# A change to a kernel

A Trainium2 kernel in Tile. Each change is traced through the code before it is run; then its result is given, and at the end why.

## The inputs

From the reference program:

~~~python
D_MODEL = 1024
BATCH = 1
SEQ = 2048
DEPTH = 1
DEC_BATCH = 8
DEC_SEQ = 1
PAST_LEN = 16384
PAGE_SIZE = 128
MIX_W = D_MODEL
GROUP_W = MIX_W // 2
RET_HEADS = 4
RET_DK = GROUP_W // RET_HEADS
RET_DV = GROUP_W // RET_HEADS
HG_HEADS = 4
HG_DK = GROUP_W // HG_HEADS
HG_DV = GROUP_W // HG_HEADS
N_IN_COLS = 8 * GROUP_W
CHUNK = 64
ROPE_BASE = 10000.0
NORM_EPS = 1e-6
kernel_name = "retention_hgrn2_parallel_heads_step"
_drawn_inputs = setup_inputs
def setup_inputs(seed: int = 0) -> dict:
    key = jax.random.key(seed)
    ks = jax.random.split(key, 12)
    f32 = jnp.float32
    return {
        "x_prompt": jax.random.normal(ks[0], (BATCH, SEQ, D_MODEL), f32),
        "x_sample": jax.random.normal(ks[1], (DEC_BATCH, DEC_SEQ, D_MODEL), f32),
        "state_ret": 0.3 * jax.random.normal(ks[2], (DEPTH, DEC_BATCH, RET_HEADS, RET_DK, RET_DV), f32),
        "state_hgrn": 0.3 * jax.random.normal(ks[3], (DEPTH, DEC_BATCH, HG_HEADS, HG_DK, HG_DV), f32),
        "norm_g": 1.0 + 0.01 * jax.random.normal(ks[4], (DEPTH, D_MODEL), f32),
        "w_in": jax.random.normal(ks[5], (DEPTH, D_MODEL, N_IN_COLS), f32) * D_MODEL ** -0.5,
        "ret_norm_g": 1.0 + 0.01 * jax.random.normal(ks[6], (DEPTH, GROUP_W), f32),
        "hg_norm_g": 1.0 + 0.01 * jax.random.normal(ks[7], (DEPTH, GROUP_W), f32),
        "hg_lb": 0.5 * jax.random.normal(ks[8], (DEPTH + 1, GROUP_W), f32),
        "w_out": jax.random.normal(ks[9], (DEPTH, 2 * GROUP_W, D_MODEL), f32) * (2 * GROUP_W) ** -0.5 * 0.5,
        "final_norm_g": 1.0 + 0.01 * jax.random.normal(ks[10], (D_MODEL,), f32),
    }
def setup_inputs(seed=0):
    import zlib
    import numpy as np
    out = dict(_drawn_inputs(seed))
    spreads = {}
    factors = {'norm_g': 11.37, 'ret_norm_g': 63.413, 'hg_norm_g': 62.221, 'final_norm_g': 33.311}
    for name, (base, spread) in spreads.items():
        noise = np.random.default_rng([zlib.crc32(name.encode()), seed]).standard_normal(out[name].shape)
        drawn = base * np.exp(spread * noise) if base else spread * noise
        out[name] = __import__('jax').numpy.asarray(drawn.astype(out[name].dtype))
    for name, factor in factors.items():
        out[name] = (out[name] * factor).astype(out[name].dtype)
    return out
~~~

## The kernel

This version passes the check below. Parts that the changes do not touch are left out, as marked.

~~~python
from contextlib import ExitStack
import numpy as np
import concourse.bass as bass
import concourse.tile as tile
from concourse import mybir
from concourse._compat import with_exitstack
from concourse.masks import make_identity
F32 = mybir.dt.float32
F32R = mybir.dt.float32r
U8 = mybir.dt.uint8
AF = mybir.ActivationFunctionType
ALU = mybir.AluOpType
PSUM = bass.MemoryType.PSUM
DRAM = bass.MemoryType.DRAM
P = 128
D = 1024
KT = D // P
T = 2048
HALF = T // 2
NB = 8
NH = 4
CH = HALF // P
GW = 512
EPS = 1e-6
KSCALE = P ** -0.5
GAMMA = [1.0 - 2.0 ** (-5 - h) for h in range(NH)]
LEVELS = [1, 2, 4, 8, 16, 32, 64]
SMALL = [1, 2, 4, 8, 16]
PACK = dict(gk=4, gkd=4, epsg=4, ng=8, hg_lb=8, id32=32, xs_t=64, lmask=16 * len(SMALL), causal=P)
PACK_AT = {n: sum(list(PACK.values())[:i]) for i, n in enumerate(PACK)}
PACK_W = sum(PACK.values())
# ... lines 32 to 34 left out
def step_kernel(ctx, tc, a, out):
# ... lines 36 to 38 left out
    sm = ctx.enter_context(tc.tile_pool(name="sm", bufs=2))
    xp = ctx.enter_context(tc.tile_pool(name="xp", bufs=1))
    wp = ctx.enter_context(tc.tile_pool(name="wp", bufs=3))
    rawp = ctx.enter_context(tc.tile_pool(name="rawp", bufs=6))
    edge = ctx.enter_context(tc.tile_pool(name="edge", bufs=1, side="right"))
    edge.tile([P, 120], F32, name="edge")
    ps_pj = ctx.enter_context(tc.tile_pool(name="ps_pj", bufs=2, space=PSUM))
# ... lines 46 to 52 left out
    vg_dram = [
        [[dr.tile([CH, P, GW], F32, tag=f"{x}{n}{ty}", name=f"{x}{n}{ty}") for ty in range(2)] for n in range(2)]
        for x in ("v_dram", "qg_dram", "kg_dram")
    ]
    qt_dram = dr.tile([2 * CH, P, GW], F32, tag="qt_dram", name="qt_dram")
# ... lines 58 to 60 left out
    w_sums_dram = [
        {op: dr.tile([P, 4, GW], F32, tag=f"ws{n}{op}", name=f"ws{n}{op}") for op in ("T1", "T2", "T3", "T4")}
# ... lines 63 to 92 left out
    const.tile([P, 104], F32, name="fill")
    dq, dk, df = (const.tile([P, 8, NB], F32, name=f"d{n}") for n in "qkf")
    def rsqrt_mean(dst, src, n, eps):
        pool.tensor_scalar(dst, src, 1.0 / n, eps, op0=ALU.mult, op1=ALU.add)
        pool.tensor_tensor(dst, dst, mhalf[: dst.shape[0], : dst.shape[1]], op=ALU.pow)
    def hi_lo(h, l, src):
        act.activation(h, src, AF.Copy)
        dve.tensor_tensor(l, src, h.bitcast(F32), op=ALU.subtract)
    def split(r, name):
        h = wp.tile([P, D], F32R, tag="wh", name=name + "h")
# ... lines 103 to 105 left out
    def behind(f):
        last = {}
        for i in reversed(nc.cur_bb.bb.instructions):
            if i.engine in (dve.engine, act.engine, sp.engine) and i.engine not in last:
                last[i.engine] = i
                if len(last) == 3:
                    break
        with ExitStack() as es:
            for i in last.values():
                es.enter_context(tc.issue_after(i))
            f()
    order = [(half, h) for half in range(2) for h in range(NH)]
    want = [g * NH + h for half, h in order for g in (HF, HQ)]
# ... lines 119 to 121 left out
    def w_load():
        if len(w_ready) < len(want):
            n, j = len(w_ready), want[len(w_ready)]
            if n >= 2 * NH:
                hl = tuple(wp.tile([P, D], F32R, tag="w" + t, name=f"w{n}_{t}") for t in "hl")
                for t, x in zip(hl, w_kept):
# ... lines 128 to 130 left out
            r = rawp.tile([P, D], F32, tag="raw", name=f"wr{n}")
            sp.dma_start(r, a["w_in"][j])
            w_ready.append(split(r, f"w{n}_"))
            for t, x in zip(w_ready[-1], w_kept):
                w_stores.append((x[n], t))
    def w_next(j):
        n = w_used[0]
        assert want[n] == j
        while len(w_ready) <= n:
            w_load()
        w_used[0] += 1
        while w_stores:
# ... lines 143 to 151 left out
        r = rawp.tile([P, 2, 512], F32, tag="raw", name=f"xr{blk}{kp}")
# ... lines 153 to 163 left out
    N_V = len(V_ORDER)
    vctx = ExitStack()
    vq = vctx.enter_context(tc.tile_pool(name="vq", bufs=1))
# ... lines 167 to 173 left out
    for n, op in enumerate(("B21", "B11")):
# ... lines 175 to 178 left out
    for op in ("T2", "T3", "T1", "B22", "T4"):
# ... lines 180 to 186 left out
    def bank(shape, name, at=None):
        if at is not None:
            return ((ps_pj, ps_lv)[at]).tile(shape, F32, tag=("pj", "lv")[at], name=name)
# ... lines 190 to 193 left out
    def tok_load(i):
        p = TOK[i]
        xr[i] = [rawp.tile([P, 4, 2 * P], F32, tag="raw", name=f"xr{i}{j}") for j in range(2)]
        for j, r in enumerate(xr[i]):
            src = a_dram[p] if spooled(i) else a["x_t"][p]
            sp.dma_start(r, src[:, 4 * j : 4 * j + 4])
        if spooled(i):
            sraw[i] = [rawp.tile([P, 2, 4, P], F32, tag="raw", name=f"S{n}_{i}") for n in range(2)]
            for n, r in enumerate(sraw[i]):
# ... lines 203 to 207 left out
    def slot(i):
        return (i - sum(same(n) for n in range(i + 1))) % 2
    def stats(i):
        p = V_ORDER[i]
        ms = sm.tile([P, 4], F32, tag="ms", name=f"ms{p}")
# ... lines 213 to 219 left out
        rsqrt_mean(rs_all[:, 2 * p : 2 * p + 2], ms[:, 0:2], D, EPS)
    spread_to = {}
    dgs = {}
    def spread_dg(i):
        t = vq.tile([P, GW], F32, tag="rk", name=f"dg{i}")
        dgs[i] = [t[:, :P], t[:, P : 2 * P]]
        for dg, c in zip(dgs[i], (2 * TOK[i], 2 * TOK[i] + 1)):
            dve.tensor_scalar(dg, ident, rs_all[:, c : c + 1], None, op0=ALU.mult)
    def spread(i):
        pt = ps_tr.tile([P, 2, P], F32, tag="tr", name=f"prs{i}")
        for j, dg in enumerate(dgs[i]):
# ... lines 231 to 235 left out
    def tok_ops(i):
        r0, r1 = xr[i]
        for j, r in enumerate((r0, r1)):
# ... lines 239 to 253 left out
        ta, tb = (rawp.tile([P, 2, 4, P], F32, tag="raw", name=f"S{n}_{i}") for n in range(2))
# ... lines 255 to 260 left out
        for n, t in enumerate(sraw[i]):
            sp.dma_start(s_dram[TOK[i]][n], t)
    sraw = {}
    def s_split(i, m):
        hl = split(sraw[i][m].rearrange("p s k t -> p (s k t)"), f"s{i}{m}")
        for n, op in enumerate((("S2", "S3"), ("S1", "S4"))[m]):
# ... lines 267 to 275 left out
    def v_out(n, c, ty, src):
        half, cc = divmod(c, CH)
        sp.dma_start(vg_dram[n][half][ty][cc], src)
    PRODUCTS = [("A11", "B11"), ("A12", "B21"), ("S2", "T2"), ("S3", "T3"), ("S1", "T1"), ("S4", "B22"), ("A22", "T4")]
    def three(ps, x, w, first, last, more=False):
        for n, (xx, ww) in enumerate(((x[0], w[0]), (x[0], w[1]), (x[1], w[0]))):
            pe.matmul(
                ps, xx, ww, start=(first and n == 0), stop=(last and n == 2), skip_group_check=more
            )
    CHAIN = [("A11", "B11", "a"), ("A12", "B21", "b"), ("S2", "T2", "a"), ("S1", "T1", "c"),
             ("S3", "T3", "a"), ("S4", "B22", "c"), ("A22", "T4", "a")]
    def turn(dst, src, cs, name):
        x = src.rearrange("p (h two d) -> p h two d", two=2, d=64)
        y = dst.rearrange("p (h two d) -> p h two d", two=2, d=64)
        t1, t2 = (vq.tile([P, GW], F32, tag="xn", name=f"t{n}{name}", bufs=2) for n in range(2))
# ... lines 291 to 296 left out
        dve.tensor_tensor(
            t1[:np_].rearrange("p (h d) -> p h d", d=64), src.rearrange("p (h d) -> p h d", d=64), c, op=ALU.mult
# ... lines 299 to 301 left out
        dve.tensor_tensor(dst, t1[:np_], t2[:np_], op=ALU.add)
# ... lines 303 to 306 left out
    def v_pair(i, after):
        n_set = i // N_V
        ca = 2 * TOK[i]
        box, banks = {}, {}
        def keep(tag, ps):
            box[tag] = vq.tile([P, GW], F32, tag="u2" if tag == "u2" else "s1", name=f"{tag}_{i}")
            act.activation(box[tag], ps, AF.Copy)
        def emit(c, ty, ps, plus):
            key = n_set == 2 and ty == 0
            if key:
# ... lines 317 to 321 left out
            src = o if plus else ps
            if plus == "p5":
                act.activation(o, ps, AF.Copy)
                dve.tensor_tensor(o, o, box[plus], op=ALU.add)
            elif plus:
                dve.tensor_tensor(o, ps, box[plus], op=ALU.add)
            elif not n_set:
                act.activation(o, ps, AF.Copy)
            if n_set and ty:
                sg = box[plus] if plus else o
                act.activation(sg, src, AF.Sigmoid)
                dve.tensor_tensor(o, src, sg, op=ALU.mult)
            elif n_set:
                turn(o, src, rot[i][:, c - ca], f"{i}{c}")
            if n_set == 1 and ty == 0:
                q_wait.append((c, o))
            elif not key:
                v_out(n_set, c, ty, o)
        for n, (x, w, b) in enumerate(CHAIN):
# ... lines 341 to 375 left out
    def tok_load0(i, k0):
        tag = {0: "s1", 4: "u2", 2: "rv", 6: "vo"}[k0]
        r = vq.tile([P, GW], F32, tag=tag, name=f"x0r{i}{k0}", bufs=3 if tag == "vo" else 1)
        x0r[i, k0] = r.rearrange("p (k t) -> p k t", k=2)
        sp.dma_start(x0r[i, k0], a["x_t"][V_ORDER[i], :, k0 : k0 + 2])
# ... lines 381 to 405 left out
    def w_sums(r0, r1):
# ... lines 407 to 410 left out
        return ("T2", r1[:, 1]), ("T3", r0[:, 1]), ("T1", r0[:, 0]), ("T4", r1[:, 0])
# ... lines 412 to 417 left out
            wr[kk] = rawp.tile([P, 2, GW], F32, tag="raw", name=f"wgr{n}{kk}")
# ... lines 419 to 428 left out
    def wg_decode_out(n):
        t, u = (vq.tile([NB, GW], F32, tag="vo", name=f"gd{n}{ty}", bufs=3) for ty in range(2))
        for ty, x in enumerate((t, u)):
# ... lines 432 to 437 left out
        hd = NH * (n - 1)
        sp.dma_start(dg_dram[hd : hd + NH].rearrange("u b d -> b u d"), u.rearrange("b (u d) -> b u d", d=P))
# ... lines 440 to 451 left out
    def wg_fetch(m, op):
        wg_raw[op] = []
        g_sums = w_sums_dram[m]
        if op not in g_sums:
            k0, c0 = 4 * (int(op[1]) - 1), GW * (int(op[2]) - 1)
        for n in range(2):
# ... lines 458 to 461 left out
            else:
                r = rawp.tile([P, 2, GW], F32, tag="raw", name=f"wg{m}{op}{n}")
                kk = slice(k0 + 2 * n, k0 + 2 * n + 2)
                sp.dma_start(r, a[f"w_{m}"][kk, :, c0 : c0 + GW].rearrange("k p n -> p k n"))
            wg_raw[op].append(r)
    def wg_split(op):
        h, l = Bop[op]
        for n, r in enumerate(wg_raw[op]):
            kk = slice(2 * n, 2 * n + 2)
            hi_lo(h[:, kk], l[:, kk], r)
    def decode_inputs():
        msd = sm.tile([NB, 2], F32, tag="msd", name="msd")
# ... lines 474 to 478 left out
        rsqrt_mean(rsd[:, 1:2], msd[:, 0:1], D, EPS)
        pool.tensor_scalar(rsd[:, 0:1], rsd[:, 1:2], KSCALE, None, op0=ALU.mult)
    def four(ps, x, w, first, last):
        for j in range(4):
            pe.matmul(ps[32 * j : 32 * j + x.shape[1]], x, w[:, j * 256 : j * 256 + 256], start=first, stop=last)
# ... lines 484 to 496 left out
    dgd = sm.tile([NB, NB], F32, tag="dgd", name="dgd", bufs=1)
    def decode_dg():
        dve.tensor_scalar(dgd, ident[:NB, :NB], rsd[:, 1:2], None, op0=ALU.mult)
    def decode_spread():
        pt = ps_tr.tile([P, NB], F32, tag="tr", name="prsd")
        pe.matmul(pt, ones[:NB, :], dgd, start=True, stop=True)
        rb = sm.tile([P, NB], F32, tag="rbd", name="rbd", bufs=1)
# ... lines 504 to 513 left out
    def plain_k(i, ps, c, ty, k, first, last):
        three(ps, av(i, f"A{c + 1}{k // 4 + 1}", k % 4), wv(f"B{k // 4 + 1}{ty + 1}", k % 4), first, last)
# ... lines 516 to 587 left out
    def r_begin():
        for x, tag in (("kT", "zl0"), ("rA", "zh1"), ("rS", "zl1")):
            zz[x] = abp.tile([P, GW], F32, tag=tag, name=x)
    heads = [slice(h * P, (h + 1) * P) for h in range(NH)]
    def r_load(c, x):
        rb_of[c, x] = vq.tile([P, GW], F32, tag="r" + x, name=f"r{x}{c}")
        src = qt_dram[c] if x == "q" else vg_dram["vg".index(x)][c // CH]["vg".index(x)][c % CH]
        sp.dma_start(rb_of[c, x], src)
    def r_flip(c):
        pt = ps_tr.tile([P, 4, P], F32, tag="tr", name=f"pkt{c}")
        for h, cc in enumerate(heads):
            pe.transpose(pt[:, h], rk[c][:, cc], ident)
        act.activation(zz["kT"], pt.rearrange("p a b -> p (a b)"), AF.Copy)
        for h, cc in enumerate(heads):
            act.activation(rk[c][:, cc], rk[c][:, cc], AF.Copy, scale=gkd[:, h : h + 1])
    def r_score(c):
        pa = ps_o.tile([P, 4, P], F32, tag="o", name=f"par{c}")
        for h, cc in enumerate(heads):
            pe.matmul(pa[:, h], zz["kT"][:, cc], rb_of[c, "q"][:, cc], start=True, stop=True)
        for h, cc in enumerate(heads):
            dve.scalar_tensor_tensor(zz["rA"][:, cc], pa[:, h], gk[:, h : h + 1], causal, op0=ALU.mult, op1=ALU.mult)
    def r_update(c):
        pu = ps_o.tile([P, 4, P], F32, tag="o", name=f"pur{c}")
        for h, cc in enumerate(heads):
            pe.matmul(pu[:, h], rk[c][:, cc], rb_of[c, "v"][:, cc], start=True, stop=True)
        rb_of[c, "u"] = pu
    def r_out(c):
        po = ps_o.tile([P, 4, P], F32, tag="o", name=f"por{c}")
        for h, cc in enumerate(heads):
# ... lines 617 to 620 left out
        for h, cc in enumerate(heads):
# ... lines 622 to 626 left out
        ms = sm.tile([P, 4], F32, tag="oms", name=f"omr{c}")
        for h, cc in enumerate(heads):
# ... lines 629 to 631 left out
        for h, cc in enumerate(heads):
# ... lines 633 to 636 left out
    def r_turn(c):
        o = rb_of[c, "o"]
        pt = ps_tr.tile([P, 4, P], F32, tag="tr", name=f"potr{c}")
        for h, cc in enumerate(heads):
            pe.transpose(pt[:, h], o[:, cc], ident)
        for h, cc in enumerate(heads):
# ... lines 643 to 646 left out
    def r_last():
        sf = vq.tile([P, GW], F32, tag="vo", name="sf", bufs=3)
        for h, cc in enumerate(heads):
# ... lines 650 to 653 left out
    def r_steps(p):
        ca, cb = 2 * p, 2 * p - 1
        cb = min(cb, 2 * N_V - 1)
        at = {}
        def put(n, *f):
            at.setdefault(n, []).extend(f)
# ... lines 660 to 673 left out
        return at
    n_tok = len(TOK)
    SPLIT_AT = 3
    for i in range(2, n_tok):
        after = {n: [] for n in range(7)}
# ... lines 679 to 702 left out
        if i + 2 < n_tok and not same(i + 2):
            at = 5 if i % N_V > 2 and i < 2 * N_V else 2
            if same(i + 1):
                at = 6
            after[at] += [lambda i=i: tok_load(i + 2)]
# ... lines 708 to 714 left out
        if m < 3:
# ... lines 716 to 718 left out
            if j == 7:
                after[0] += [lambda m=m: wg_decode_out(m)]
                for n, (_, op, _) in enumerate(CHAIN):
                    after[n] = [lambda m=m, op=op: wg_fetch(m, op)] + after[n]
        if i >= N_V - 1 and j in (7, 0) and i < n_tok - 1:
            for n, (_, op, _) in enumerate(CHAIN):
# ... lines 725 to 735 left out
    pools = {}
    def scan_pools():
        vctx.close()
        pools["ep"] = ectx.enter_context(tc.tile_pool(name="ep", bufs=1, side="right"))
        pools["vp"] = ctx.enter_context(tc.tile_pool(name="vp", bufs=12))
        pools["tp"] = ctx.enter_context(tc.tile_pool(name="tp", bufs=4))
        up = pools["up"] = rctx.enter_context(tc.tile_pool(name="up", bufs=1))
        pools["A"] = up.tile([P, CH, P], F32, tag="Ah", name="Ah")
        dve.memset(pools["A"], 0.0)
        pools["S"] = [up.tile([P, P], F32, tag=f"S{u}", name=f"S{u}") for u in range(NH)]
# ... lines 746 to 749 left out
    def seg_steps(w, half, seg, name, evac):
        t0, n, blk, b0 = seg
        box = {}
        def step(part):
            if part == 0:
                box["ps"] = ps_pj.tile([P, n], F32, tag="pj", name=f"pj{name}_{t0}")
# ... lines 756 to 758 left out
            ps = box["ps"]
            for k in range(part * 2, part * 2 + 2):
                kk = slice(k * P, (k + 1) * P)
                for i, (ww, x) in enumerate(((wh, xh), (wh, xl), (wl, xh))):
# ... lines 763 to 766 left out
        return [(n / 400, lambda p=p: step(p)) for p in range(4)] + [(0, lambda: evac(t0, n, box["ps"]))]
    def w_load_ahead():
        while len(w_ready) < min(w_used[0] + AHEAD, len(want)):
            w_load()
    def sub_steps(half, j, name, evac, seg_list=None):
        box = []
        def w():
            if not box:
                box.append(w_next(j))
            return box[0]
        return [seg_steps(w, half, seg, name, evac) for seg in SEGS[half]]
    def values(n, half, ty, h, g):
        v = pools["vp"].tile([P, 4, P], F32, tag="v", name=f"v{n}{half}{ty}{h}{g}")
        sp.dma_start(v, vg_dram[n][half][ty][4 * g : 4 * g + 4, :, h * P : (h + 1) * P].rearrange("c t d -> t c d"))
        return v
    def hgrn_proj(half, h):
        name = f"h{half}{h}"
        u = {}
        def alloc():
            if not u:
                for x, n, b in (("f", HALF + NB, 1), ("k", HALF + NB, 2), ("q", HALF + NB, 1), ("qt", HALF, 2)):
                    u[x] = pools["ep"].tile([P, n], F32, tag=f"u{x}", name=f"{x}{name}", bufs=b)
            return u
        def evac_f(t0, n, ps):
            f, k = alloc()["f"], u["k"]
            tt = slice(t0, t0 + n)
            xr = pools["tp"].tile([P, 512], F32, tag="tmp", name=f"fx{name}{t0}")
            sg = pools["tp"].tile([P, 512], F32, tag="tmp", name=f"fs{name}{t0}")
            act.activation(sg[:, :n], ps, AF.Sigmoid)
            act.activation(xr[:, :n], ps, AF.Sigmoid, scale=-1.0)
            act.activation(f[:, tt], sg[:, :n], AF.Identity, scale=lb1[:, h : h + 1], bias=lb[:, h : h + 1])
            act.activation(k[:, tt], xr[:, :n], AF.Copy, scale=lb1[:, h : h + 1])
        def evac_q(t0, n, ps):
            f, q, qt = (alloc()[x] for x in ("f", "q", "qt"))
            tt = slice(t0, t0 + n)
            sg = pools["tp"].tile([P, 512], F32, tag="tmp", name=f"qs{name}{t0}")
            act.activation(sg[:, :n], ps, AF.Sigmoid)
            dve.tensor_tensor(q[:, tt], ps, sg[:, :n], op=ALU.mult)
            m = min(t0 + n, HALF)
            dve.tensor_tensor(qt[:, t0:m], q[:, t0:m], f[:, t0:m], op=ALU.mult)
        steps = [
            sub_steps(half, HF * NH + h, "f" + name, evac_f),
# ... lines 809 to 817 stand in the diff
                c = 4 * g + j
                pe.transpose(pt[:, j], kT[:, c * P : (c + 1) * P], ident)
# ... lines 820 to 841 stand in the diff
            ms = sm.tile([P, 4], F32, tag="oms", name=f"oms{name}{g}")
            for j in range(4):
                jk = pools["tp"].tile([P, P], F32, tag="jk", name=f"jk{name}{g}{j}", bufs=1)
                act.activation(jk, po[:, j], AF.Square, accum_out=ms[:, j : j + 1])
            rs = sm.tile([P, 4], F32, tag="ors", name=f"ors{name}{g}")
            rsqrt_mean(rs, ms, P, eps)
            ob[g] = pools["tp"].tile([P, 4, P], F32, tag="ob", name=f"ob{name}{g}", bufs=2)
            for j in range(4):
                dve.scalar_tensor_tensor(
                    ob[g][:, j], po[:, j], rs[:, j : j + 1], gcol(4 * g + j), op0=ALU.mult, op1=ALU.mult
                )
        def tr(g):
            pt = ps_tr.tile([P, 4, P], F32, tag="tr", name=f"pot{name}{g}")
            for j in range(4):
                pe.transpose(pt[:, j], ob[g][:, j], ident)
            ot = pools["tp"].tile([P, 512], F32, tag="ot", name=f"ot{name}{g}", bufs=2)
            act.activation(ot, pt.rearrange("p a b -> p (a b)"), AF.Copy, scale=ng[:, hd : hd + 1])
            pool.dma_start(
                o_dram[hd, :, half * HALF + g * 512 : half * HALF + (g + 1) * 512], ot
            )
        return dict(k0=lambda: kt(0), k1=lambda: kt(1), u0=lambda: uu(0), u1=lambda: uu(1),
                    o0=lambda: oo(0), o1=lambda: oo(1), t0=lambda: tr(0), t1=lambda: tr(1))
# ... lines 864 to 868 left out
    def keep_state(half, hd, name):
        if half == 0:
            return None
        old = sm.tile([P, P], F32, tag="old", name=f"old{name}", bufs=1)
        dve.tensor_copy(old, pools["S"][hd - NH])
        return old
    def hgrn_rec(half, h, u):
        name = f"h{half}{h}"
        hd = NH + h
        f, k, q, qt = u["f"], u["k"], u["q"], u["qt"]
        A = pools["A"]
        box = {}
        vcol, gcol = (lambda c, n=n: box[n, c // 4][:, c % 4] for n in "vg")
        def load():
            for g in range(2):
                box["v", g], box["g", g] = values(0, half, 1, h, g), values(2, half, 1, h, g)
        def views(b):
            return (
                qt.rearrange("p (n two b) -> p n two b", two=2, b=b),
                k[:, :HALF].rearrange("p (n two b) -> p n two b", two=2, b=b),
            )
        def spans(li):
            if li == 0:
                return f[:, :HALF]
            at = HALF - (HALF >> (li - 1))
            return box["fp"][:, at : at + (HALF >> li)]
        def products():
            box["fp"] = pools["ep"].tile([P, HALF], F32, tag="fp", name=f"fp{name}")
# ... lines 897 to 902 stand in the diff
            nb = HALF // (2 * b)
            two = spans(li).rearrange("p (n two) -> p n two", two=2)
            dve.tensor_tensor(
                kv[:, :, 0, :], kv[:, :, 0, :], two[:, :, 1:2].to_broadcast([P, nb, b]), op=ALU.mult
            )
            dve.tensor_tensor(
                qv[:, :, 1, :], qv[:, :, 1, :], two[:, :, 0:1].to_broadcast([P, nb, b]), op=ALU.mult
            )
        def keep(li):
            b = LEVELS[li]
            ss = pools["ep"].tile([P, 3 * 512], F32, tag="kept", name=f"kept{name}{li}")
            act.activation(ss[:, 512:], k[:, :HALF], AF.Copy)
            act.activation(
                ss[:, :512].rearrange("p (n b) -> p n b", b=b), views(b)[0][:, :, 1, :], AF.Copy
            )
            box["kept"] = ss
            update(li)
        def small(dst, li, ss=None):
            b = LEVELS[li]
            m = 32 // (2 * b)
            for c in range(CH):
                for i in range(4):
                    at = c * P + 32 * i
                    if ss is None:
                        kk = k[:, at : at + 32]
                        n0 = (c * 4 + i) * m
                        qq = views(b)[0][:, n0 : n0 + m, 1, :]
                    else:
                        kk = ss[:, 512 + at : 512 + at + 32]
                        qq = ss[:, at // 2 : at // 2 + 16]
                    pe.matmul(dst[32 * i : 32 * i + 32, c], kk, qq, start=True, stop=True)
        def put(src, li):
            b = LEVELS[li]
            m = 32 // (2 * b)
            mk = lmask[:, li * 16 : (li + 1) * 16].rearrange("p (n b) -> p n b", b=b)
            dve.copy_predicated(
                box["Ab"].rearrange("p c (n two b) -> p c n two b", two=2, b=b)[:, :, :, 1, :],
                mk.unsqueeze(1).to_broadcast([P, CH, m, b]),
                src.rearrange("p c (n b) -> p c n b", b=b),
            )
        def scores0():
            box["Ab"] = pools["up"].tile([P, CH, 32], F32, tag="Ab", name=f"Ab{name}")
            pa = ps_lv.tile([P, 2, CH, 32], F32, tag="lv", name=f"pa{name}")
            pd, p0 = pa[:, 0], pa[:, 1, :, :16]
            for c in range(CH):
# ... lines 948 to 950 left out
            small(p0, 0)
            update(0)
            products()
            dve.tensor_tensor(
                box["Ab"], pd, id32.unsqueeze(1).to_broadcast([P, CH, 32]), op=ALU.mult
            )
            put(p0, 0)
            keep(1)
        def scores(li):
            pl = ps_lv.tile([P, 2, CH, 16], F32, tag="lv", name=f"pl{name}{li}")
            small(pl[:, 0], li, box["kept"])
            small(pl[:, 1], li + 1)
            update(li + 1)
            put(pl[:, 0], li)
            put(pl[:, 1], li + 1)
            keep(li + 2)
        def scores3():
            p5 = ps_lv.tile([P, CH, 32], F32, tag="lv", name=f"pl{name}5")
            p6 = ps_lv.tile([64, CH, 64], F32, tag="lv", name=f"pl{name}6")
            ss = box["kept"]
            for c in range(CH):
                for i in range(2):
                    at = c * P + 64 * i
                    pe.matmul(
                        p5[64 * i : 64 * i + 32, c], ss[:, 512 + at : 512 + at + 32],
                        ss[:, at // 2 : at // 2 + 32], start=True, stop=True,
                    )
            for c in range(CH):
                pe.matmul(
                    p6[:, c], k[:, c * P : c * P + 64], qt[:, c * P + 64 : (c + 1) * P],
                    start=True, stop=True,
                )
            update(6)
            for i in (0, 64):
                act.activation(A[i : i + 32, :, i + 32 : i + 64], p5[i : i + 32], AF.Copy)
            act.activation(A[0:64, :, 64:128], p6, AF.Copy)
# ... lines 987 to 1006 stand in the diff
    t_dram = {
        (x, n): dr.tile([P, 2, 4, GW], F32, tag=f"t{x}{n}", name=f"t_dram{x}{n}") for x in "hl" for n in range(2)
    }
    traw = {}
    def t_load_raw(k):
        traw[k] = [rawp.tile([P, 2, GW], F32, tag="raw", name=f"wot{k}{n}") for n in range(3)]
        for n in range(2):
            sp.dma_start(
                traw[k][n].rearrange("p a b -> p (a b)"), a["w_out"][(k + 4 * n) * P : (k + 4 * n + 1) * P, :]
            )
    def t_sum(k, n):
        ra, rb, t = traw[k]
# ... lines 1019 to 1026 left out
    def t_spool(k, n):
        ra, rb, t = traw[k]
        for x, y in zip("hl", split((t, ra)[n].rearrange("p a b -> p (a b)"), f"wos{k}{n}")):
            pool.dma_start(t_dram[x, n][:, :, k], y.bitcast(F32).rearrange("p (a b) -> p a b", a=2))
    dec = {}
    def d_load(hd):
        ty, h = divmod(hd, NH)
        S = rawp.tile([P, NB, P], F32, tag="raw", name=f"dS{hd}")
        vb = rawp.tile([P, NB, P], F32, tag="raw", name=f"dv{hd}")
        sp.dma_start(S, (a["state_ret"], a["state_hgrn"])[ty][0, :, h].rearrange("b d v -> d b v"))
        sp.dma_start(vb, vd_dram[ty, :, h * P : (h + 1) * P].partition_broadcast(P))
        dec["l", hd] = (S, vb)
    def d_mul(hd, n):
        ty, h = divmod(hd, NH)
        S, vb = dec["l", hd]
        if n == 0:
            kd = dk[:, hd].unsqueeze(2).to_broadcast([P, NB, P])
            dve.tensor_tensor(vb, vb, kd, op=ALU.mult)
        elif ty == 1:
            fd = df[:, hd].unsqueeze(2).to_broadcast([P, NB, P])
            dve.tensor_tensor(S, S, fd, op=ALU.mult)
    def d_add(hd):
        ty, h = divmod(hd, NH)
        S, vb = dec["l", hd]
# ... lines 1051 to 1053 left out
            dve.tensor_tensor(S, S, vb, op=ALU.add)
        if hd == 0:
            dec["q"] = pools["up"].tile([P, 8, 32], F32, tag="dqp", name="dqp")
            dve.tensor_copy(dec["q"][:, :, 8:32], zero.unsqueeze(1).to_broadcast([P, 8, 24]))
            dve.tensor_copy(dec["q"][:, :, 0:8], dq)
    def d_mm(hd):
        S, vb = dec["l", hd]
        ty, h = divmod(hd, NH)
        sp.dma_start(out[("new_ret_sample", "new_hgrn_sample")[ty]][0, :, h].rearrange("b d v -> d b v"), S)
        e = pools["tp"].tile([P, 512], F32, tag="tmp", name=f"de{hd}")
        pt = ps_o.tile([P, 256], F32, tag="o", name=f"pd{hd}")
        four(pt, dec["q"][:, hd], S.rearrange("p b d -> p (b d)"), True, True)
        act.activation(e[:, :256], pt, AF.Copy)
# ... lines 1067 to 1075 stand in the diff
        x = dec["o"]
        ms = sm.tile([8 * NB, 1], F32, tag="dms", name="dms")
        jk = pools["tp"].tile([8 * NB, P], F32, tag="jk", name="dsq", bufs=1)
        act.activation(jk, x, AF.Square, accum_out=ms)
        rsqrt_mean(ms, ms, P, EPS)
        dec["ms"] = ms
    def d_rs():
        dve.scalar_tensor_tensor(dec["o"], dec["o"], dec["ms"], dec["g"], op0=ALU.mult, op1=ALU.mult)
    def d_tr():
        pt = ps_tr.tile([P, 8 * NB], F32, tag="tr", name="pdt")
        pe.transpose(pt, dec["o"], ident[: 8 * NB, : 8 * NB])
        dve.tensor_tensor(
            dq, pt.rearrange("p (u b) -> p u b", b=NB), ng.unsqueeze(2).to_broadcast([P, 8, NB]), op=ALU.mult
# ... lines 1089 to 1091 left out
        wd[k] = rawp.tile([P, D], F32, tag="raw", name=f"wd{k}")
        before = next(i for i in reversed(nc.cur_bb.bb.instructions) if i.engine == sp.engine)
# ... lines 1094 to 1099 left out
    def wd_out():
        y, ms = dec["y"], sm.tile([P, 2], F32, tag="yms", name="ymsd")[:NB]
        for i in range(2):
            cc = slice(i * GW, i * GW + GW)
            t = pools["tp"].tile([P, GW], F32, tag="tmp", name=f"yd{i}")[:NB]
# ... lines 1105 to 1110 left out
        rsqrt_mean(ms[:, 0:1], ms[:, 0:1], D, EPS)
# ... lines 1112 to 1114 left out
    for hd, at in enumerate((4.22, 5.01, 5.24, 6.01, 6.16, 6.31, 7.01, 7.22)):
        steps = [d_load, lambda hd: d_mul(hd, 0), lambda hd: d_mul(hd, 1), d_add, d_mm]
        for f, d in zip(steps, (0, 0.06, 0.085, 0.11, 0.25)):
            side_at.append((at + d, lambda f=f, hd=hd: f(hd)))
    for k, at in enumerate((0.5, 1.1, 2.1, 3.1)):
        steps = [t_load_raw] + [lambda k, n=n: t_sum(k, n) for n in range(4)]
        steps += [lambda k, n=n: t_spool(k, n) for n in range(2)]
        for f, d in zip(steps, (0, 0.1, 0.115, 0.13, 0.145, 0.17, 0.22)):
            side_at.append((at + d, lambda f=f, k=k: f(k)))
    side_at.sort(key=lambda t: t[0])
    def side_steps(i):
        return [(at - i, f) for at, f in side_at if i <= at < i + 1]
    def place(steps, extra):
        out_, extra = [], list(extra)
        for n, s in enumerate(steps):
            while extra and extra[0][0] <= n / len(steps):
# ... lines 1131 to 1142 stand in the diff
            at += w
        for _, s in rec[n:]:
            s()
    def weave(steps, extra, lo=0.0, hi=1.0):
        out_, n = [], 0
        for i, s in enumerate(steps):
            while n < len(extra) and lo + (hi - lo) * n / len(extra) <= i / len(steps):
                out_.append((0, extra[n]))
                n += 1
            out_.append(s)
        return out_ + [(0, e) for e in extra[n:]]
    def unit(i):
        half, h = order[i]
        u, subs = hgrn_proj(half, h)
        steps = []
        if i in SEG_MAJOR:
            for n in range(len(SEGS[half])):
# ... lines 1160 to 1164 left out
                steps += group
        else:
            for sub in subs:
                for g in sub:
                    steps += g
        return steps, u
    SEG_MAJOR = (0, 3, 4, 7)
    def x_steps(blk):
        if blk == 1:
            return [lambda kp=kp: x_split(1, kp, x_raw[1, kp]) for kp in range(4)] + [x_decode]
        raw = {}
        def load(kp):
            raw[kp] = x_load(blk, kp)
        def part(kp):
            behind(lambda: x_split(blk, kp, raw[kp]))
            if kp + 1 < 4:
                load(kp + 1)
        return [lambda: (x_alloc(blk), load(0))] + [lambda kp=kp: part(kp) for kp in range(4)]
# ... lines 1183 to 1187 left out
        def part(j):
            oh, ol = wo[i]
            k = 4 * i + j
            r = rawp.tile([P, D], F32, tag="raw", name=f"wor{k}")
            sp.dma_start(r, a["w_out"][k * P : (k + 1) * P, :])
            act.activation(oh[:, j], r, AF.Copy)
            dve.tensor_tensor(ol[:, j], r, oh[:, j].bitcast(F32), op=ALU.subtract)
        return [alloc] + [lambda j=j: part(j) for j in range(4)]
    x2 = x_steps(2)
    sides = {
        (0, 0): lambda: x_steps(1),
        (3, 1): lambda: x2[:3],
        (3, 2): lambda: x2[3:],
# ... lines 1201 to 1207 stand in the diff
        fill, u = unit(i)
        fill = place(fill, [(at, lambda f=f: behind(f)) for at, f in side_steps(i)])
        if i == 0:
            head = [n for n, (w, f) in enumerate(fill) if w][:8]
            early = [fill[n][1] for n in head]
            fill = [x for n, x in enumerate(fill) if n not in head]
            x_raw.update({(1, kp): x_load(1, kp) for kp in range(4)})
            for n, f in enumerate(early):
                f()
                if n in (0, 1, 2, 4, 6, 7):
                    tail_f.pop(0)()
            r_last()
            actx.close()
# ... lines 1221 to 1228 stand in the diff
    t1, t2 = [], []
    def topv(op, k):
        if op in ("T1", "T2"):
            return [t[k] for t in (t1 if op == "T1" else t2)]
        return [t[:, k] for t in Top[op]]
    def t_load(n, pair):
        for x, t in zip("hl", Top[n]):
            pool.dma_start(t, t_dram[x, pair[0]][:, pair[1]])
    def t2_load():
        for x in "hl":
            t2.append([pools["vp"].tile([P, GW], F32R, tag="v", name=f"oT2{x}{n}") for n in range(4)])
            for n in range(4):
                pool.dma_start(t2[-1][n], t_dram[x, 0][:, 0, n])
    def y_load(x_src, n, name):
        y = rawp.tile([P, D], F32, tag="raw", name=f"y{name}")
        sp.dma_start(y[:n], x_src)
        return y
    def finish_y(ps, y, dst, n, name, junk):
        ms = sm.tile([P, 2], F32, tag="yms", name=f"yms{name}")
# ... lines 1248 to 1252 left out
        rsqrt_mean(ms[:n, 0:1], ms[:n, 0:1], D, EPS)
# ... lines 1254 to 1256 left out
    def junk():
        junks[0] += 1
        return pools["tp"].tile([P, 512], F32, tag="tmp", name=f"yj{junks[0]}")
    oc = {}
    def o_load(c):
        r = rawp.tile([P, 8, P], F32, tag="raw", name=f"or{c}")
        sp.dma_start(r, o_dram[:, :, c * P : (c + 1) * P].rearrange("h p t -> p h t"))
        oc[c] = split(r.rearrange("p h t -> p (h t)"), f"oc{c}_")
    def out_steps(c):
        box = {}
        def part(kh, i, s):
            if (kh, i, s) == pairs[0] + (0,):
                if c not in oc:
                    o_load(c)
                if c + 2 < PLAIN:
                    o_load(c + 2)
                box["ps"] = [
# ... lines 1274 to 1276 left out
            ps = box["ps"][i]
            wh, wl = wo[kh]
            for k in range(4 * kh + 2 * s, 4 * kh + 2 * s + 2):
                kk = slice(k * P, (k + 1) * P)
                for n, (o, w) in enumerate(((oh, wh), (oh, wl), (ol, wh))):
                    pe.matmul(
                        ps, o[:, kk], w[:, k % 4, i * 512 : (i + 1) * 512],
                        start=(k == 0 and n == 0), stop=(k == KT - 1 and n == 2),
                    )
            if (kh, i, s) == pairs[1] + (0,):
                box["y"] = y_load(a["x_prompt"][0, c * P : (c + 1) * P, :], P, f"c{c}")
            if (kh, i, s) == pairs[-1] + (1,):
                rows = slice(c * P, (c + 1) * P)
                finish_y(box["ps"], box["y"], out["y_prompt"][0, rows, :], P, f"c{c}", junk)
        pairs = [(kh, i) for kh in range(2) for i in range(2)]
# ... lines 1292 to 1298 stand in the diff
        for c, r in zip((2 * i, 2 * i + 1), oraw[i]):
            sp.dma_start(r, o_dram[:, :, c * P : (c + 1) * P].rearrange("h p t -> p h t"))
    def op_views(i):
        ra, rb = oraw[i]
        return ra[:, 0:4], ra[:, 4:8], rb[:, 0:4], rb[:, 4:8]
    def queued(f, engines):
        with ExitStack() as es:
            for e in engines:
                before = next(i for i in reversed(nc.cur_bb.bb.instructions) if i.engine == e.engine)
                es.enter_context(tc.issue_after(before))
            f()
    def op_s12(i):
        a11, a12, a21, a22 = op_views(i)
        ta, tb = (rawp.tile([P, 2, 4, P], F32, tag="raw", name=f"oS{n}_{i}") for n in range(2))
        osum[i] = (ta, tb)
        dve.tensor_tensor(tb[:, 0], a21, a22, op=ALU.add)
        dve.tensor_tensor(ta[:, 0], tb[:, 0], a11, op=ALU.subtract)
    def op_s34(i):
        a11, a12, a21, a22 = op_views(i)
        ta, tb = osum[i]
        dve.tensor_tensor(ta[:, 1], a11, a21, op=ALU.subtract)
        dve.tensor_tensor(tb[:, 1], a12, ta[:, 0], op=ALU.subtract)
    def op_pair(i, src, n0, n1, pl=None):
        src = src.rearrange("p a b -> p (a b)") if len(src.shape) == 3 else src.rearrange("p s a b -> p (s a b)")
        if pl is None:
            h, l = split(src, f"op{i}{n0}")
        else:
            h, l = (pl.tile([P, D], F32R, tag="q" + t, name=f"op{i}{n0}{t}", bufs=2) for t in "hl")
            hi_lo(h, l, src)
        for n, o in enumerate((n0, n1)):
            oop[i, o] = [x[:, n * GW : (n + 1) * GW] for x in (h, l)]
    def op_a(i):
        op_pair(i, oraw[i][0], "A11", "A12")
    def op_s23(i):
        op_pair(i, osum[i][0], "S2", "S3")
    def op_s14(i):
        op_pair(i, osum[i][1], "S1", "S4", op)
    def op_a22(i):
        h, l = (pools["tp"].tile([P, GW], F32R, tag=t, name=f"op{i}A22{t}", bufs=2) for t in ("ks", "ob"))
        hi_lo(h, l, op_views(i)[3].rearrange("p a b -> p (a b)"))
        oop[i, "A22"] = (h, l)
    xro = {}
    def xr_load(i):
        for c in (2 * i, 2 * i + 1):
            xro[c] = op.tile([P, D], F32, tag="xro", name=f"xro{c}", bufs=3)
            sp.dma_start(xro[c], a["x_prompt"][0, c * P : (c + 1) * P, :])
    def y_sq(c, col, ms):
        jk = pools["tp"].tile([P, GW], F32, tag="tmp", name=f"yj{c}{col}")
        act.activation(jk, xro[c][:, col], AF.Square, accum_out=ms)
    def y_out(c, ms, last):
        rows = slice(c * P, (c + 1) * P)
        pool.tensor_tensor(ms[:, 0:1], ms[:, 0:1], ms[:, 1:2], op=ALU.add)
        rsqrt_mean(ms[:, 0:1], ms[:, 0:1], D, EPS)
        cols = [slice(0, 512), slice(512, D)] if last else [slice(0, D)]
        for n, cc in enumerate(cols):
# ... lines 1354 to 1356 left out
            ((sp, act)[n] if last else pool).dma_start(out["y_prompt"][0, rows, cc], xro[c][:, cc])
    def o_pair(i, after):
        ca, cb = 2 * i, 2 * i + 1
        last = cb == T // P - 1
        box = {}
        lo, hi = slice(0, GW), slice(GW, D)
        ms = {c: sm.tile([P, 2], F32, tag="yms", name=f"yms{c}") for c in (ca, cb)}
        def keep(key):
            box[key] = pools["tp"].tile([P, GW], F32, tag="tmp", name=f"o{key}_{i}")
            return box[key]
        for step, n in enumerate((0, 1, 2, 4, 5, 3, 6) if last else (0, 1, 2, 4, 5, 6, 3)):
# ... lines 1368 to 1373 left out
            if n == 0:
                act.activation(keep("s1"), ps, AF.Copy)
                dve.tensor_tensor(xa[:, lo], xa[:, lo], box["s1"], op=ALU.add)
# ... lines 1377 to 1379 left out
            elif n == 2:
                dve.tensor_tensor(keep("u2"), ps, box["s1"], op=ALU.add)
            elif n == 4:
                dve.tensor_tensor(keep("u4"), ps, box["u2"], op=ALU.add)
                dve.tensor_tensor(xa[:, hi], xa[:, hi], box["u4"], op=ALU.add)
                dve.tensor_tensor(xb[:, hi], xb[:, hi], box["u4"], op=ALU.add)
            elif n == 5:
# ... lines 1387 to 1389 left out
                dve.tensor_tensor(xb[:, lo], xb[:, lo], box["u2"], op=ALU.add)
            elif n == 3:
                dve.tensor_tensor(xb[:, hi], ps, xb[:, hi], op=ALU.add)
                dve.tensor_tensor(xb[:, lo], ps, xb[:, lo], op=ALU.add)
                y_sq(cb, hi, ms[cb][:, 0:1])
                if not last:
                    y_sq(cb, lo, ms[cb][:, 1:2])
                    y_out(cb, ms[cb], last)
            else:
                dve.tensor_tensor(xb[:, lo], xb[:, lo], ps, op=ALU.subtract)
                if last:
                    y_sq(cb, lo, ms[cb][:, 1:2])
                    y_out(cb, ms[cb], last)
            for f in after.get(step, ()):
                queued(f, (dve,) if i > p0 else (act,) if step == 6 else ())
    p0 = PLAIN // 2
    o_load(0)
# ... lines 1407 to 1427 stand in the diff
    for x in "hl":
        t1.append([
            pools["vp"].tile([P, GW], F32R, tag="v", name=f"oT1{x}{n}") if x == "h"
            else oe.tile([P, GW], F32R, tag=f"T1{x}{n}", name=f"oT1{x}{n}") for n in range(4)
        ])
        for n in range(4):
# ... lines 1434 to 1443 stand in the diff
        i, st_ = ((4, 0), (4, 4), (5, 1), (5, 4))[n]
        wd_at[i] += [(st_, lambda n=n: wd_load(2 * n)), (st_, lambda n=n: wd_load(2 * n + 1))]
        i, st_ = ((4, 3), (5, 0), (5, 4), (6, 1))[n]
        wd_at[i] += [(st_, lambda n=n: wd_mm(2 * n)), (st_, lambda n=n: wd_mm(2 * n + 1))]
    wd_at[2] += [(0, d_ms), (2, d_rs), (4, d_tr)]
    wd_at[5] += [(0, lambda: dec.update(y=y_load(a["x_sample"], NB, "d")))]
    wd_at[6] += [(2, wd_out)]
    for i in range(p0, n_pairs):
        after = {}
        if i + 1 < n_pairs:
            after = {
                0: [lambda i=i: op_load(i + 1)],
                1: [lambda i=i: op_a(i + 1)],
                2: [lambda i=i: op_s12(i + 1)],
                3: [lambda i=i: op_s34(i + 1)],
                4: [lambda i=i: op_s23(i + 1)],
                5: [lambda i=i: op_s14(i + 1), lambda i=i: xr_load(i + 1)],
                6: [lambda i=i: op_a22(i + 1)],
# ... lines 1462 to 1474 left out
def _layout(x_prompt, x_sample, state_ret, state_hgrn, norm_g, w_in, ret_norm_g, hg_norm_g,
# ... lines 1476 to 1499 left out
    half = P // 2
    expo = np.arange(half, dtype=f32) / f32(half)
# ... lines 1502 to 1512 left out
    arrays["epsg"] = (EPS * gam ** (-2 * s)).astype(f32)
# ... lines 1514 to 1542 left out
~~~

## The check

Each version is built for the chip and then run in the instruction-level simulator with its race detector on. The run must end, and the outputs must be finite and agree with the reference within bounds. A version can fail by a data race, a semaphore race, a deadlock, NaN or inf, wrong values, a read of memory that it has not written, or a refusal by the build. The simulator fills memory that was never written with NaN and refuses most reads of bytes that still belong to an earlier tile. Tile gives a tile its slot at its first write; tiles of one tag take their slots in the order in which the code first writes them, while other ready work may be reordered; a deadlock over slots is found when the kernel is built.

## Change 1, to the kernel above

~~~diff
--- before.py
+++ after.py
@@ -809,9 +809,12 @@
             sub_steps(half, HQ * NH + h, "q" + name, evac_q),
         ]
         return u, steps
-    def tail_steps(half, hd, acol, qcol, vcol, kT, decay, old, eps, gcol, name, ksb, ns):
-        st = pools["up"].tile([P, ns, P], F32, tag=f"st{ns}", name=f"st{name}")
+    def tail_steps(half, hd, acol, qcol, vcol, kT, decay, box, eps, gcol, name, ksb, ns):
         ob = {}
+        def st_tile():
+            if "st" not in box:
+                box["st"] = pools["up"].tile([P, ns, P], F32, tag=f"st{ns}", name=f"st{name}")
+            return box["st"]
         def kt(g):
             pt = ps_tr.tile([P, 4, P], F32, tag="tr", name=f"pk{name}{g}")
             for j in range(4):
@@ -820,22 +823,24 @@
             ksb[g] = pools["tp"].tile([P, 4, P], F32, tag="ks", name=f"ks{name}{g}", bufs=2)
             act.activation(ksb[g], pt, AF.Copy)
         def uu(g):
+            st = st_tile()
             pu = ps_lv.tile([P, 4, P], F32, tag="lv", name=f"pu{name}{g}")
             for j in range(4):
                 pe.matmul(pu[:, j], ksb[g][:, j], vcol(4 * g + j), start=True, stop=True)
             for j in range(4):
                 c = 4 * g + j
                 dst = st[:, c % ns] if c < CH - 1 else pools["S"][hd - NH]
-                src = old if c == 0 else st[:, (c - 1) % ns]
+                src = box["old"] if c == 0 else st[:, (c - 1) % ns]
                 if src is None:
                     dve.tensor_copy(dst, pu[:, j])
                 else:
                     dve.scalar_tensor_tensor(dst, src, decay(c), pu[:, j], op0=ALU.mult, op1=ALU.add)
         def oo(g):
+            st = st_tile()
             po = ps_o.tile([P, 4, P], F32, tag="o", name=f"po{name}{g}")
             for j in range(4):
                 c = 4 * g + j
-                src = old if c == 0 else st[:, (c - 1) % ns]
+                src = box["old"] if c == 0 else st[:, (c - 1) % ns]
                 pe.matmul(po[:, j], acol(c), vcol(c), start=True, stop=src is None)
                 if src is not None:
                     pe.matmul(po[:, j], qcol(c), src, start=False, stop=True)
@@ -897,6 +902,8 @@
             for li in range(len(LEVELS)):
                 two = spans(li).rearrange("p (n two) -> p n two", two=2)
                 dve.tensor_tensor(spans(li + 1), two[:, :, 0], two[:, :, 1], op=ALU.mult)
+            box["dec"] = sm.tile([P, CH], F32, tag="dec", name=f"dec{name}")
+            dve.tensor_copy(box["dec"], spans(len(LEVELS)))
         def update(li):
             b = LEVELS[li]
             qv, kv = views(b)
@@ -987,20 +994,22 @@
             for i in range(4):
                 pp = slice(32 * i, 32 * i + 32)
                 act.activation(A[pp, :, pp], box["Ab"][pp], AF.Copy)
-        old = keep_state(half, hd, name)
         t = tail_steps(
             half, hd, lambda c: A[:, c], lambda c: qt[:, c * P : (c + 1) * P], vcol, k,
-            lambda c: spans(7)[:, c : c + 1], old, EPS, gcol, name, {}, CH,
+            lambda c: box["dec"][:, c : c + 1], box, EPS, gcol, name, {}, CH,
         )
+        def begin():
+            box["old"] = keep_state(half, hd, name)
         def last():
             if half == 1:
                 pool.dma_start(out["new_hgrn_prompt"][0, 0, h], pools["S"][hd - NH])
-        steps = [(1.0, scores0), (2.3, lambda: scores(1)), (0, load), (2.3, lambda: scores(3)), (2.3, scores3)]
-        steps += [(1.9, t["k0"]), (0.3, t["k1"]), (0.9, t["u0"]), (0.8, t["u1"]),
-                  (1.2, t["o0"]), (0.6, t["o1"]), (1.4, t["t0"]), (0.6, t["t1"]), (0, last)]
+        levels = [(0.08, scores0), (0.3, lambda: scores(1)), (0.4, load), (0.52, lambda: scores(3)),
+                  (0.74, scores3), (0.93, t["k0"]), (0.96, t["k1"])]
+        rest = [(0.02, begin), (0.12, t["u0"]), (0.24, t["u1"]), (0.36, t["o0"]), (0.44, t["o1"]),
+                (0.6, t["t0"]), (0.7, t["t1"]), (0.7, last)]
         if half == 0:
-            steps.insert(0, (0, lambda: collect(h, u)))
-        return steps
+            levels.insert(0, (0.0, lambda: collect(h, u)))
+        return levels, rest
     def collect(h, u):
         for dst, key in ((dq, "q"), (dk, "k"), (df, "f")):
             dve.tensor_copy(dst[:, NH + h], u[key][:, HALF:])
@@ -1067,9 +1076,9 @@
         for i in range(2):
             act.dma_start(d_dram[hd, i::2], e[i : i + 103 : 34, i * P : i * P + P])
     def d_norm():
-        x = sm.tile([8 * NB, P], F32, tag="old", name="do", bufs=1)
+        x = pools["tp"].tile([8 * NB, P], F32, tag="dgt", name="do", bufs=2)
         pool.dma_start(x, d_dram.rearrange("u b d -> (u b) d"))
-        g = pools["tp"].tile([8 * NB, P], F32, tag="dgt", name="dgt", bufs=1)
+        g = pools["tp"].tile([8 * NB, P], F32, tag="dgt", name="dgt", bufs=2)
         pool.dma_start(g, dg_dram.rearrange("u b d -> (u b) d"))
         dec["o"], dec["g"] = x, g
     def d_ms():
@@ -1131,12 +1140,12 @@
                 out_.append((0, extra.pop(0)[1]))
             out_.append(s)
         return out_ + [(0, s) for _, s in extra]
-    def merge(fill, rec, span=0.98):
-        total, due = sum(w for w, _ in fill), sum(w for w, _ in rec)
-        at, n, need = 0.0, 0, 0.0
+    def merge(fill, *recs):
+        rec = sorted((t for r in recs for t in r), key=lambda t: t[0])
+        total = sum(w for w, _ in fill)
+        at, n = 0.0, 0
         for w, s in fill:
-            while n < len(rec) and (need + rec[n][0]) * span * total <= at * due:
-                need += rec[n][0]
+            while n < len(rec) and rec[n][0] * total <= at:
                 rec[n][1]()
                 n += 1
             s()
@@ -1201,7 +1210,7 @@
         (4, 0): lambda: x_steps(3),
         (7, 1): lambda: wo_steps(0),
     }
-    rec = []
+    levels, rest, late = [], [], []
     tail = r_steps(N_V)
     tail_f = [lambda n=n: [f() for f in tail[n]] for n in sorted(tail)]
     for i in range(len(order)):
@@ -1221,8 +1230,9 @@
             x0p.append(ctx.enter_context(tc.tile_pool(name="x0p", bufs=1, side="right")))
             x_alloc(1)
             scan_pools()
-        merge(fill, rec)
-        rec = hgrn_rec(*order[i], u)
+        merge(fill, levels, late)
+        late = rest
+        levels, rest = hgrn_rec(*order[i], u)
     fg = pools["tp"].tile([P, D], F32, tag="fg", name="fg", bufs=1)
     sp.dma_start(fg, a["final_norm_g"].partition_broadcast(P))
     Top = {}
@@ -1292,7 +1302,7 @@
         if c == PLAIN - 1:
             pairs = [(kh, i) for i in (1, 0) for kh in range(2)]
         return [(1.3, lambda kh=kh, i=i, s=s: part(kh, i, s)) for kh, i in pairs for s in range(2)]
-    PLAIN = 2
+    PLAIN = 4
     oraw, osum, oop = {}, {}, {}
     def op_load(i):
         oraw[i] = [rawp.tile([P, 8, P], F32, tag="raw", name=f"or{c}") for c in (2 * i, 2 * i + 1)]
@@ -1407,21 +1417,20 @@
     o_load(1)
     wo1 = wo_steps(1)
     wo1[0]()
-    for n, s in zip((0, 2, 4, 5), wo1[1:]):
-        rec.insert(n, (0, s))
     Top["T4"] = [w[:, :, GW:] for w in wo[0]]
     Top["B11"] = [w[:, :, :GW] for w in wo[0]]
     Top["B21"] = [w[:, :, :GW] for w in wo[1]]
     Top["B22"] = [w[:, :, GW:] for w in wo[1]]
     fill = []
-    for c in range(2):
+    for c in range(PLAIN):
         fill += out_steps(c)
     fill = place(fill, sorted([
-        (0.05, d_norm), (0.3, t2_load), (0.35, lambda: op_load(1)), (0.55, lambda: op_s12(1)),
-        (0.65, lambda: op_s34(1)), (0.75, lambda: op_a(1)), (0.85, lambda: op_s23(1)),
-        (0.9, lambda: t_load("T4", (1, 0))),
+        *((0.02 + 0.04 * n, s) for n, s in enumerate(wo1[1:])),
+        (0.2, d_norm), (0.6, t2_load), (0.65, lambda: op_load(p0)), (0.75, lambda: op_s12(p0)),
+        (0.8, lambda: op_s34(p0)), (0.85, lambda: op_a(p0)), (0.9, lambda: op_s23(p0)),
+        (0.95, lambda: t_load("T4", (1, 0))),
     ], key=lambda t: t[0]))
-    merge(fill, rec, 0.95)
+    merge(fill, [(0.6 * at, f) for at, f in levels], [(0.6 * at, f) for at, f in late], [(0.58 + 0.5 * at, f) for at, f in rest])
     rctx.close()
     ectx.close()
     oe = ctx.enter_context(tc.tile_pool(name="oe", bufs=1, side="right"))
@@ -1434,10 +1443,10 @@
             pool.dma_start(t1[-1][n], t_dram[x, 1][:, 1, n])
     op = ctx.enter_context(tc.tile_pool(name="op", bufs=1))
     Top["T3"] = [op.tile([P, 4, GW], F32R, tag="T3" + t, name="oT3" + t) for t in "hl"]
-    xr_load(1)
-    op_s14(1)
+    xr_load(p0)
+    op_s14(p0)
     t_load("T3", (0, 1))
-    op_a22(1)
+    op_a22(p0)
     n_pairs = T // P // 2
     wd_at = {i: [] for i in range(p0, n_pairs)}
     for n in range(4):
~~~

### Trace

1. The diff, hunk by hunk.
 - `tail_steps`: `st` becomes lazy through `st_tile()`, kept in `box["st"]` (pool `up`, tag `st8`, one buffer); `old` becomes `box["old"]`.
 - `products`: a new tile `box["dec"]` (`sm`, tag `dec`, two buffers) takes a copy of `spans(7)`.
 - `hgrn_rec`: one weighted list becomes `levels` and `rest`, with absolute fractions; `keep_state` moves into `begin`.
 - `d_norm`: `do` moves from tag `old` to `dgt`, now two buffers.
 - `merge`: takes several lists and sorts them by time.
 - Unit loop: `rest` of a unit runs one unit later than its `levels`.
 - `PLAIN` goes 2 to 4; `wo1` parts move into `place`; the last merge scales three lists; the literals 1 become `p0`.

2. The schedule by hand. With `merge(fill, levels, late)`, then `late = rest`, then `levels, rest = hgrn_rec(...)`: fill 0 carries nothing; fill 1 carries L0; fill 2 carries L1 and R0; fill 4 carries L3 and R2; fill 7 carries L6 and R5. The final merge carries L7, R6 and R7. Each step runs once, and `rec[n:]` flushes leftovers. R(i) therefore shares a fill with L(i+1) and with the projection of unit i+2.

3. Does L(i+1) overwrite `A` before R(i) has read it? `oo` reads `acol(c)`, that is `A[:, c]`, at 0.36 and 0.44. The writes `act.activation(A[...])` stand in `scores3` at 0.74. In the final fill R6 reads by 0.264 and L7 writes at 0.444; R7 reads at 0.58 + 0.18 = 0.76 and later. Program order is reads before writes, and Tile adds the waits. Closed.

4. `fp` has one buffer. L(i+1) calls `products` at 0.08 and R(i) needs the decay at 0.12. `box["dec"]` serves that: `spans(7)` starts at 1024 - (1024 >> 6) = 1008 and is 1024 >> 7 = 8 wide, which matches `[P, CH]`. The copy follows the loop `for li in range(len(LEVELS))`, whose last trip writes `spans(7)`. Two `dec` buffers hold unit i and unit i+1; unit i+2 writes only in fill i+3, after R(i). The operand is an fp32 `[P, 1]` scalar in SBUF, legal for VectorE. Its wait on the copy comes from Tile; the Trainium skill's VectorE page warns that the pipeline drain alone does not make such a scalar read safe.

5. `qt` has two buffers and `oo` reads it through `qcol`. Units i, i+1 and i+2 are now all concerned in fill i+2. When is `qt` of unit i+2 first written? By `evac_q`, not by `alloc()`. For units not in `SEG_MAJOR` all `f` segments come first, so `evac_q` comes past 0.5, after `o1` at 0.44. For `SEG_MAJOR` units 3, 4 and 7 the grouping lines and `SEGS` are left out. If the first segment is a whole 512-column block, as the x tiles `[P, 2, 512]` suggest, `evac_q` for it stands near 512/1032 = 0.496, also after 0.44. If it were shorter, the write would merely wait for a slot; `oo` needs none of its results, and its inputs `st`, `A`, `v` and PSUM tag `o` do not depend on that write in the printed lines. No cycle appears.

6. `k` has two buffers: `kt` reads it at 0.93 and 0.96 of fill i+1, and unit i+2 writes it later. `f` has one: `scores0` at 0.08 reads all of `f` in `products`, and the next `f` is first written by the first `evac_f`, after four weighted steps of a segment of the next unit. With a 512-wide segment that is about a quarter of the fill. `ks` has two: filled at 0.93/0.96, read at 0.12/0.24, refilled at 0.93.

7. `v` tiles, 12 slots. `load` takes four at 0.4 of fill i+1, two of them held to `o0` at 0.36 and two to `o1` at 0.44 of fill i+2, while the next `load` takes four at 0.4: at most eight in all. Final fill: unit 7 loads at 0.24, unit 6 releases at 0.264, `t2_load` takes eight at 0.6, giving 4 + 8 = 12. Then `t1` needs four `h` tiles after the merge; R7's `o1` at 0.8 has freed them. Exactly enough.

8. State. `begin` at 0.02 precedes `u0` at 0.12. For unit 4 `keep_state` reads `S[0]` in fill 6; unit 0's `u1` wrote it in fill 2. For half 0 `box["old"]` is None, so the first chunk copies `pu` and `oo` stops at its first matmul. `old` has one buffer, dead after `o0` at 0.36. Final fill: L7's `k1` stands at 0.576, R7's `begin` at 0.59, so `ksb` is filled before use. `st` lies in `up`, and `rctx.close()` follows the merge.

9. `do` under tag `old` would now have met unit 7's `old`; with `dgt` at two buffers `do` and `dgt` both fit. `d_mm` of head 7 ends at 7.47, before `d_norm` at 0.2 of the last fill.

10. Do the `wo1` parts come before the matmuls that read them? Fill has 4 × 8 = 32 steps. Parts at 0.02, 0.06, 0.10, 0.14 land before steps 1, 2, 4, 5. Step 4 is `(kh, i, s) = (1, 0, 0)` and reads k = 4, 5, parts 0 and 1. Step 5 reads k = 6, 7, parts 2 and 3. Part 3 is placed just before step 5. Closed, with no step to spare.

11. `wh`/`wl`, three slots: oc0, oc1, oc2, then oc3 at the start of c = 1 after oc0's last use. `op_a` at 0.85 and `op_s23` at 0.9 reuse those of oc1 and oc2, both finished by 0.75. `raw`, six slots: two `op_load`, two sums and one `y` late in the fill, which fits.

12. `p0` = 2, so `op_load(2)` reads chunks 4 and 5, written by half 0 units whose rest ended by fill 5. `wd_at` keys run 2 to 7; 2, 4, 5 and 6 are used. `PLAIN` is bound before `out_steps` runs, so `c == 3` takes the reversed pairs.

13. Space: `dec` adds 64 bytes and `dgt` 512 per partition. Totals cannot be formed from the printed lines; the growth is small.

14. Forecast: every longer lifetime meets a matching buffer or an earlier read. The riskiest new access is `qt` of unit i read beside unit i+2's projection, closed by `o1` at 0.44 against `evac_q` near 0.5. What stays open is a tight space total and the unprinted segment grouping. A pass is expected.

Verdict before the run: it passes the check (chance of passing: 77 in 100).

### Result

The version passed the check.

## Why change 1 passed

A near version deadlocked:

~~~text
DeadlockException: Deadlock detected!
Tile oldh13_10246 (needed by I-10247, InstTensorCopy from kernel.py::878) is waiting for a slot of tag 'old' of pool 'sm' (bufs=1); all of that tag's slots are held by do_9958.
Tile oT1h0_10483 (needed by I-10487, InstDMACopy from kernel.py::1443) is waiting for a slot of tag 'v' of pool 'vp' (bufs=12); all of that tag's slots are held by oT2h0_10254, oT2h1_10255, oT2h2_10256, oT2h3_10257, oT2l0_10262, oT2l1_10263, oT2l2_10264, oT2l3_10265, v01130_9980, v01131_9984, v21130_9982, v21131_9986.
[cut]
~~~

From that version to this one:

~~~diff
--- before.py
+++ after.py
@@ -1077,7 +1077,7 @@
             act.dma_start(d_dram[hd, i::2], e[i : i + 103 : 34, i * P : i * P + P])
     def d_norm():
-        x = sm.tile([8 * NB, P], F32, tag="old", name="do", bufs=1)
+        x = pools["tp"].tile([8 * NB, P], F32, tag="dgt", name="do", bufs=2)
         pool.dma_start(x, d_dram.rearrange("u b d -> (u b) d"))
-        g = pools["tp"].tile([8 * NB, P], F32, tag="dgt", name="dgt", bufs=1)
+        g = pools["tp"].tile([8 * NB, P], F32, tag="dgt", name="dgt", bufs=2)
         pool.dma_start(g, dg_dram.rearrange("u b d -> (u b) d"))
         dec["o"], dec["g"] = x, g
~~~

The change delays a unit's `rest`, so the last unit's `begin` runs late in the final merge, at 0.58 + 0.5 × 0.02 = 0.59. There `keep_state` takes tag `old` of `sm`, which has `bufs=1`. `d_norm` is placed at 0.2 of the same fill, and its `do` is read until `d_tr`, which `wd_at[2]` runs in the pair loop, after that merge.

In the near version `do` used tag `old`. It was written first, and `oldh13` then needed the slot. The message says so: `oldh13_10246` waits, "held by do_9958". The second wait likely follows from it: without `old`, the last unit's chunk-0 update and its `oo` steps cannot run. The `v01130`, `v01131`, `v21130` and `v21131` tiles stay held beside eight `oT2` tiles, and `oT1h0_10483` gets no slot. The remaining links are cut from the message.

The line that keeps this version right is `x = pools["tp"].tile([8 * NB, P], F32, tag="dgt", name="do", bufs=2)`: `do` and `dgt` each have a slot, and `old` serves only `keep_state`. The deciding rule, that a tag's tiles share `bufs` slots given at first write, and that this deadlocks where every slot is held and no holder's last use can be reordered ahead of the waiting write, comes from the text of the check, the code's tags and the message.

The trace in hindsight. Step 9 decided it: `do` under `old` "would now have met unit 7's `old`", which the near version's message confirms, though step 9 gave no hold time for `do`. Step 7's count, 4 + 8 = 12, matches the twelve holders in the message.

Step 14, however, ranks `qt` as the riskiest access and leaves out `old`, the place that actually broke.

Step 5 rested on the left-out `SEGS` grouping and a guessed 512-wide segment; step 6 used the same guess. Step 13 could not form the space total. The pass settles both doubts, slots and space, for this build; the chip was not run.

To carry over. When a change delays a step that takes a one-buffer tag, list every other tile of that tag and compare first write and last read in the new order.
